# A change to a kernel

A Trainium2 kernel in raw Bass. Each change is traced through the code before it is run; then its result is given, and at the end why.

## The inputs

From the reference program:

~~~python
D_MODEL = 2048
BATCH = 1
SEQ = 256
DEPTH = 2
N_MIXERS = 4
WIDTH = D_MODEL
EPS = 1e-6
CONV_WIDTH = 31
HG_HEAD_DIM = 128
HG_HEADS = WIDTH // HG_HEAD_DIM
HG_CHUNK = 64
DA_HEAD_DIM = 128
DA_HEADS = WIDTH // (2 * DA_HEAD_DIM)
DA_V_DIM = 2 * DA_HEAD_DIM
ROPE_THETA = 500000.0
ROPE_DIM = DA_HEAD_DIM // 4
Q_BLOCK = 128
FN_GROUPS = 8
FN_GROUP_DIM = WIDTH // FN_GROUPS
N_CONV = len(range(0, DEPTH, N_MIXERS))
N_HGRN = len(range(1, DEPTH, N_MIXERS))
N_DIFF = len(range(2, DEPTH, N_MIXERS))
N_FNET = len(range(3, DEPTH, N_MIXERS))
DEPTH_2 = 1
NUM_MIXERS = 2
ATT_HEAD_DIM = 64
ATT_Q_HEADS = D_MODEL // ATT_HEAD_DIM
ATT_KV_HEADS = ATT_Q_HEADS // 8
ATT_GROUP = ATT_Q_HEADS // ATT_KV_HEADS
WINDOW = 128
ATT_BLOCK = WINDOW
ROPE_THETA_2 = 10000.0
QKV_WIDTH = (ATT_Q_HEADS + 2 * ATT_KV_HEADS) * ATT_HEAD_DIM
SSM_D_INNER = 2 * D_MODEL
SSM_HEAD_DIM = 64
SSM_HEADS = SSM_D_INNER // SSM_HEAD_DIM
SSM_GROUPS = 8
SSM_HEADS_PER_GROUP = SSM_HEADS // SSM_GROUPS
def setup_inputs(seed=0):
    out = dict(first_inputs(seed))
    for name, value in second_inputs(seed + 1).items():
        if name != "x":
            out[name + "_2"] = value
    return out
def setup_inputs(seed=0):
    import zlib
    import numpy as np
    out = dict(_drawn_inputs(seed))
    spreads = {}
    factors = {'conv_norm': 3.629,
     'conv_dw_b': 2.884,
     'conv_ln_g': 4.503,
     'conv_ln_b': 5.29,
     'hgrn_o_norm': 5.939,
     'mixer_norm_2': 8.0,
     'ffn_norm_2': 6.002,
     'attn_q_norm_2': 8.0,
     'attn_k_norm_2': 8.0,
     'attn_sinks_2': 41.104}
    for name, (base, spread) in spreads.items():
        noise = np.random.default_rng([zlib.crc32(name.encode()), seed]).standard_normal(out[name].shape)
        drawn = base * np.exp(spread * noise) if base else spread * noise
        out[name] = jnp.asarray(drawn.astype(out[name].dtype))
    for name, factor in factors.items():
        out[name] = (out[name] * factor).astype(out[name].dtype)
    return out
~~~

## The kernel

This version passes the check below. Parts that the changes do not touch are left out, as marked.

~~~python
from contextlib import ExitStack
import numpy as np
import concourse.bass as bass
from concourse import mybir
F32 = mybir.dt.float32
F32R = mybir.dt.float32r
I32 = mybir.dt.int32
ACT = mybir.ActivationFunctionType
ALU = mybir.AluOpType
AX = mybir.AxisListType
P = 128
D = 2048
S = 256
TB = S // P
KT = D // P
GC = 512
CK = 2
CPG = KT // CK
SLOTS = 4
EPS = 1e-6
# ... lines 21 to 25 left out
HPG = GC // P
HD = 64
QH = D // HD
KVH = QH // 8
D_FF = 5632
FKT = D_FF // P
FJ = D_FF // GC
FCH = FKT // CK
# ... lines 34 to 39 stand in the diff
    def __init__(self, iters, per_iter, chunk0, pair0, uses0, chunks=CPG, lead=0):
        self.chunk0, self.pair0, self.uses0 = chunk0, pair0, uses0
        assert iters == 1 or per_iter % 2 == 0
        self.uses_per = [sum(self.pair(k) == p for k in range(per_iter)) for p in range(2)]
        head = [(k, c) for cs in (range(chunks - 4), (chunks - 4, chunks - 3), (chunks - 2, chunks - 1))
                for k in range(lead) for c in cs]
        self.seq = head + [(k, c) for k in range(lead, per_iter) for c in range(chunks)]
        self.last = {k: i for i, (k, c) in enumerate(self.seq) if c == chunks - 1}
# ... lines 48 to 54 left out
    def done(self, j, k):
        return self.base(j) + self.last[k] + 1
    def use(self, j, k):
        return self.uses0[self.pair(k)] + j * self.uses_per[self.pair(k)] + k // 2
    def end(self, k):
        return self.last[k] + 1
# ... lines 61 to 70 left out
def is_first(j):
    return isinstance(j, int) and j == 0
class Hooks(dict):
    def put(self, tick, step):
        self.setdefault(tick, []).append(step)
        return self
    def later(self, ticks):
        return Hooks({t - ticks: steps for t, steps in self.items() if t >= ticks})
    def with_(self, other):
        for t, steps in other.items():
            self.setdefault(t, []).extend(steps)
        return self
def build(nc, t, out):
    ph = phases()
    ctx = ExitStack()
    with ctx:
        def sb(stack, name, shape, dt=F32):
            return stack.enter_context(nc.sbuf_tensor(name, shape, dt))
        def sem(name):
            return ctx.enter_context(nc.semaphore(name))
        raw = sb(ctx, "raw", [P, SLOTS, CK, GC])
        w_hi = sb(ctx, "w_hi", [P, SLOTS, CK, GC], F32R)
        w_lo = sb(ctx, "w_lo", [P, SLOTS, CK, GC], F32R)
        x = sb(ctx, "x", [P, TB, D])
        h_hi = sb(ctx, "h_hi", [P, KT, S], F32R)
        h_lo = sb(ctx, "h_lo", [P, KT, S], F32R)
# ... lines 97 to 103 stand in the diff
        none = sb(ctx, "none", [P, 2])
        mix = ExitStack()
        y_hi = sb(mix, "y_hi", [P, KT, S], F32R)
        ones = sb(mix, "ones", [P, P])
        lmask = sb(mix, "lmask", [P, len(LEVELS), P], I32)
        wmask = sb(mix, "wmask", [P, 3 * P])
        inv_freq = sb(mix, "inv_freq", [P, HD // 2])
        onorm = sb(mix, "onorm", [P, P])
        qkn = sb(mix, "qkn", [P, 2, HD])
# ... lines 113 to 118 stand in the diff
        vpad = sb(conv_s, "vpad", [P, KT, VP])
        cy = sb(conv_s, "cy", [P, KT, S])
        szt = sb(conv_s, "szt", [P, KT, S])
        atok = sb(conv_s, "atok", [P, TB, GC])
        sg = sb(conv_s, "sg", [P, TB, GC])
        rows = cy[0:ROWS, 0:8, :].rearrange("p a b -> p (a b)")
        ln_std = sb(conv_s, "ln_std", [P, S])
# ... lines 126 to 134 left out
        qT = sb(hs, "qT", [P, HPG, S])
        kf = sb(hs, "kf", [P, HPG, S])
        kb = sb(hs, "kb", [P, HPG, S])
        Bc = sb(hs, "Bc", [P, HPG, S])
        Xc = sb(hs, "Xc", [P, HPG, S])
        E = sb(hs, "E", [P, 2, 2, HPG, S])
        ST = sb(hs, "ST", [P, 2, HPG, 2, P])
        ssh = sb(hs, "ssh", [P, 3, 2 * HPG])
# ... lines 143 to 161 left out
        mix.close()
        f_hi = sb(ctx, "f_hi", [P, FKT, S], F32R)
        f_lo = sb(ctx, "f_lo", [P, FKT, S], F32R)
        acc = ctx.enter_context(nc.psum_tensor("acc", [P, 2, TB, GC], F32))
        T = ctx.enter_context(nc.psum_tensor("T", [P, 4, 512], F32))
        T01 = T[:, 0:2, :]
        T23 = T[:, 2:4, :]
        raw_in = [sem(f"raw_in{s}") for s in range(SLOTS)]
        hi_ready, split_ready, chunk_used = sem("hi_ready"), sem("split_ready"), sem("chunk_used")
        pair_free = [sem("pair_free0"), sem("pair_free1")]
        small_in, table_in, x_in = sem("small_in"), sem("table_in"), [sem(f"x_in{k}") for k in range(4)]
        const_ready, feat_T, feat_ready = sem("const_ready"), sem("feat_T"), sem("feat_ready")
        lb_diff, lb_ready = sem("lb_diff"), sem("lb_ready")
        x_done = sem("x_done")
        n_sq, n_ms, n_std, n_rstd, n_T, n_hi, n_lo = (sem(f"norm_{s}") for s in ("sq", "ms", "std", "rstd", "T", "hi", "lo"))
# ... lines 177 to 184 stand in the diff
            sem(f"att_{s}") for s in ("cs", "ang", "ev", "sq", "ss", "std", "rope", "T", "cp"))
        a_s, a_sm, a_m, a_p, a_sink, a_pt, a_ptc, a_o, a_y, a_yT, a_hi, a_lo = (
            sem(f"att_{s}") for s in ("s", "sm", "m", "p", "sink", "pt", "ptc", "o", "y", "yT", "yhi", "ylo"))
        f_g, f_y, f_T, f_h, f_l = (sem(f"ffn_{s}") for s in ("g", "y", "T", "hi", "lo"))
        out_ready, out_done = sem("out_ready"), sem("out_done")
        def rounded(ap):
            return ap.bitcast(F32)
        def flat(ap):
            return ap.rearrange("p a b -> p (a b)")
        def group_columns(k):
            return slice(k * GC, (k + 1) * GC)
        def slots(base, i):
            return base + i, i % SLOTS, base * (16 // SLOTS) + 16 * (i // SLOTS + 1)
        block = ctx.enter_context(nc.Block())
        @block.sync
        def _(sp):
# ... lines 201 to 203 left out
            def stream(name, j, source):
                base = ph[name].base(j)
                for i, (k, c) in enumerate(ph[name].seq):
# ... lines 207 to 210 left out
                    sp.dma_start(raw[:, slot, :, :], W[c * CK * P:(c + 1) * CK * P, bass.ds(col, GC)]
                                 .rearrange("(k p) n -> p k n", p=P)).then_inc(raw_in[slot], 16)
            W = t["conv_w_in"][0]
            ab = lambda j: stream("conv_ab", j, lambda k: (W, k * D + j * GC))
# ... lines 215 to 217 left out
            stream("conv_z", 0, lambda k: (W, 2 * D + k * GC))
            stream("conv_out", 0, lambda k: (t["conv_w_out"][0], k * GC))
            with sp.Fori(0, 4) as j:
                stream("hgrn", j, lambda k: (t["hgrn_w_in"][0], k * D + j * GC))
            stream("hgrn_z", 0, lambda k: (t["hgrn_w_in"][0], 4 * D + k * GC))
            stream("hgrn_out", 0, lambda k: (t["hgrn_w_out"][0], k * GC))
            stream("kv_q", 0, lambda k: (t["attn_w_qkv_2"][0], (k - 1) * GC if k else D))
            stream("att_out", 0, lambda k: (t["attn_w_o_2"][0], k * GC))
            with sp.Fori(0, FJ) as j:
                stream("gate_up", j, lambda k: (t[("ffn_w_gate_2", "ffn_w_up_2")[k]][0], j * GC))
            stream("down", 0, lambda k: (t["ffn_w_down_2"][0], k * GC))
            for k in range(4):
                sp.wait_ge(out_ready, k + 1)
                sp.dma_start(out.rearrange("a (b p) d -> p (a b) d", p=P)[:, :, group_columns(k)],
                             x[:, :, group_columns(k)]).then_inc(out_done, 16)
# ... lines 233 to 239 stand in the diff
                pool.wait_ge(c_a, j + 1)
                pool.wait_ge(c_sg, j + 1)
                nc.gpsimd.tensor_tensor(atok[:, :, :], atok[:, :, :], sg[:, :, :], ALU.mult).then_inc(c_v, 1)
            for n in range(ph["conv_out"].chunk0):
                pool.wait_ge(hi_ready, n + 1)
                slot = n % SLOTS
                nc.gpsimd.tensor_tensor(w_lo[:, slot, :, :], raw[:, slot, :, :], rounded(w_hi[:, slot, :, :]),
                                        ALU.subtract).then_inc(split_ready, 1)
# ... lines 248 to 250 left out
        def _(pe):
            def transposes(dst, src, done):
                for q in range(4):
                    for tb in range(TB):
                        at = (q % 2) * S + tb * P
                        last = nc.tensor.transpose(dst[:, q // 2, at:at + P], src[:, tb, q * P:(q + 1) * P], ident[:, :])
                last.then_inc(done, 1)
            def stream(name, j, hi, lo, hooks=None, need=None):
                p = ph[name]
                base = p.base(j)
                for i, (k, c) in enumerate(p.seq):
# ... lines 262 to 267 left out
                    for kk in range(CK):
                        for tb in range(TB):
                            kt = c * CK + kk
                            o, a = acc[:, p.pair(k), tb, :], slice(tb * P, (tb + 1) * P)
                            nc.tensor.matmul(o, hi[:, kt, a], w_hi[:, slot, kk, :], start=kt == 0, stop=False)
                            nc.tensor.matmul(o, hi[:, kt, a], w_lo[:, slot, kk, :], start=False, stop=False)
                            last = nc.tensor.matmul(o, lo[:, kt, a], w_hi[:, slot, kk, :], start=False,
                                                    stop=kt == p.chunks * CK - 1)
                    last.then_inc(chunk_used, 1)
                    for f in (hooks or {}).get(i, ()):
                        f()
            def x_turn(s, k, free=None):
# ... lines 280 to 289 left out
                transposes(T23 if s == 0 and k % 2 else T01, x[:, :, group_columns(k)], n_T)
            def x_turns(name, s, free):
                at = Hooks()
                for k in range(4):
                    at.put(ph[name].end(k) + (4 if ph[name].last[k] == ph[name].last.get(0, 0) + 2 else 2),
# ... lines 295 to 299 left out
            for kt in range(KT):
                last = nc.tensor.transpose(T[:, 2 + kt // 8, (kt % 8) * ROWS:(kt % 8 + 1) * ROWS],
                                           rows[:, kt * P:(kt + 1) * P], ident[0:ROWS, 0:ROWS])
            last.then_inc(feat_T, 1)
# ... lines 304 to 306 left out
            def v_turn(j):
                pe.wait_ge(c_v, j + 1)
                if not is_first(j):
                    pe.wait_ge(c_pad, 2 * j)
                transposes(T01, atok, c_T)
            def ab(j):
                if is_first(j):
                    stream("conv_ab", j, h_hi, h_lo, Hooks().put(0, lambda: x_turn(0, 2)).put(1, lambda: x_turn(0, 3)), normed(0))
                else:
                    stream("conv_ab", j, h_hi, h_lo, Hooks().put(5, lambda: v_turn(j - 1)))
# ... lines 317 to 320 left out
            def z_turn(k):
# ... lines 322 to 326 left out
                transposes(T01, sg, c_zT)
            def mean():
                for half in range(2):
                    pe.wait_ge(c_tap, 3 * GROUP_TAPS + (half + 1) * HALF_TAPS)
                    for kt in (range(14), range(14, KT))[half]:
                        last = nc.tensor.matmul(T[:, 2, 0:S], ones[:, :], cy[:, kt, :], start=kt == 0, stop=kt == KT - 1)
                last.then_inc(c_mean, 1)
            def variance():
                for q in range(4):
                    pe.wait_ge(c_sq, q + 1)
                    for i in range(4):
                        last = nc.tensor.matmul(T[:, 3, 0:S], ones[:, :],
                                                (atok, sg)[q % 2].rearrange("p a (b c) -> p (a b) c", c=S)[:, i, :],
                                                start=q == 0 and i == 0, stop=q == 3 and i == 3)
                    last.then_inc(c_var, 1)
            at = Hooks().put(5, lambda: v_turn(3))
            for k in range(3):
                at.put(8 * k + 12, lambda k=k: z_turn(k))
            stream("conv_z", 0, h_hi, h_lo, at)
            z_turn(3)
            mean()
            variance()
            stream("conv_out", 0, y_hi, y_lo, x_turns("conv_out", 1, (c_zc, 8)), lambda c: pe.wait_ge(c_lo, c // 2 + 1))
# ... lines 350 to 356 stand in the diff
            def level(j, l):
                pe.wait_ge(g_G, 9 * j + l + 1)
                if l:
                    pe.wait_ge(g_S, 9 * j + l)
                e = E[:, l % 2, :, :, :]
                for h in range(HPG):
                    for b in range(2):
# ... lines 364 to 371 stand in the diff
                for h in range(HPG):
                    v = lambda s: vtok[:, s, h * P:(h + 1) * P]
                    for tb in range(TB):
                        o = T[:, tb, h * P:(h + 1) * P]
                        nc.tensor.matmul(o, ST[:, 1, h, tb, :], v(tb), start=True, stop=False)
                        last = nc.tensor.matmul(o, ST[:, 0, h, 1 - tb, :], v(1 - tb), start=False, stop=True)
                last.then_inc(g_av, 1)
            def process(j):
                at = Hooks().put(0, lambda: turn(j, 0, qtok)).put(1, lambda: turn(j, 1, aftok)).put(3, lambda: turn(j, 2, abtok))
# ... lines 381 to 383 left out
            def qaai(j):
                if is_first(j):
# ... lines 386 to 403 left out
            def k_turn():
                pe.wait_ge(a_rp, 1)
                for h in range(KVH):
                    for tb in range(TB):
                        last = nc.tensor.transpose(T[:, h // 2, (h % 2) * S + tb * P:(h % 2) * S + tb * P + P],
                                                   kdup[:, tb, h, :, :].rearrange("p a b -> p (a b)"), ident[:, :])
                last.then_inc(a_T, 1)
            def q_turn(g):
# ... lines 412 to 415 left out
                transposes(T01, ar, a_T)
            def scores(g, half):
# ... lines 418 to 422 left out
                for h in range(4 * half, 4 * half + 4):
                    r = slice(HD * (h % 2), HD * (h % 2) + HD)
                    nc.tensor.matmul(T[:, h % 4, 0:P], aqT[r, h // 2, 0:P], kT[r, g, 0:P], start=True, stop=True)
                    nc.tensor.matmul(T[:, h % 4, P:3 * P], aqT[r, h // 2, P:S], kT[r, g, :], start=True,
                                     stop=True).then_inc(a_s, 1)
            def turn_p(g, i):
                for h in (2 * i, 2 * i + 1):
# ... lines 430 to 434 left out
                    for b in range(3):
                        last = nc.tensor.transpose(T[:, h % 2, b * P:(b + 1) * P], sm[:, h, b * P:(b + 1) * P], ident[:, :])
                    last.then_inc(a_pt, 1)
            def mix_v(g, i):
                for h in (2 * i, 2 * i + 1):
                    pe.wait_ge(a_ptc, 8 * g + h + 1)
                    v = lambda tb: kvtok[:, tb, S + g * HD:S + (g + 1) * HD]
                    o = lambda tb: T[:, 2 + tb, h * HD:(h + 1) * HD]
# ... lines 443 to 448 left out
            at = Hooks().put(14, k_turn)
# ... lines 450 to 462 left out
            def f_turn(j):
                pe.wait_ge(f_y, j + 1)
                if not is_first(j):
                    pe.wait_ge(f_l, 2 * j)
                transposes(T01, fg, f_T)
            def gu(j):
                if is_first(j):
                    stream("gate_up", j, h_hi, h_lo, x_turns("att_out", 3, None).later(32), normed(3))
                else:
                    stream("gate_up", j, h_hi, h_lo, Hooks().put(3, lambda: f_turn(j - 1)))
# ... lines 473 to 476 left out
            stream("down", 0, f_hi, f_lo, Hooks().put(3, lambda: f_turn(FJ - 1)),
                   lambda c: pe.wait_ge(f_l, 2 * (c // 2 + 1)))
        @block.scalar
        def _(act):
            A = nc.scalar.activation
# ... lines 482 to 497 left out
            def stream(name, j, hooks=None):
                base = ph[name].base(j)
                for i in range(len(ph[name].seq)):
# ... lines 501 to 504 left out
                    A(w_hi[:, slot, :, :], raw[:, slot, :, :], ACT.Copy).then_inc(hi_ready, 1)
                    for f in (hooks or {}).get(i, ()):
                        f()
            def evacuate(name, j, k, norm, dst, func=ACT.Copy, done=None):
                act.wait_ge(n_rstd, norm + 1)
                act.wait_ge(chunk_used, ph[name].done(j, k))
                for tb in range(TB):
                    A(dst[:, tb, :], acc[:, ph[name].pair(k), tb, :], func, scale=rs[:, norm, tb:tb + 1]).then_inc(pair_free[ph[name].pair(k)], 1)
                nc.scalar.drain().then_inc(done, 1)
            def x_hi(s, k):
                act.wait_ge(n_T, 4 * s + k + 1)
                bank = 2 * (k % 2) if s == 0 else 0
                for q in range(4):
                    kt = 4 * k + q
                    last = A(h_hi[:, kt, :], T[:, bank + q // 2, (q % 2) * S:(q % 2 + 1) * S], ACT.Copy,
                             scale=feat[:, kt, R_NORM0 + s:R_NORM0 + s + 1])
                last.then_inc(n_hi, 1)
            def x_squares(s, k):
                if s == 0:
                    act.wait_ge(x_in[k], 16)
                else:
                    act.wait_ge(x_done, 4 * (s - 1) + k + 1)
                nc.scalar.drain()
                for tb in range(TB):
                    last = A(fg[:, tb, :], x[:, tb, group_columns(k)], ACT.Square, accum_out=ssq[:, tb, k:k + 1])
# ... lines 530 to 536 stand in the diff
                at = Hooks()
                for k in range(4):
                    e = ph[name].end(k)
                    at.put(e + 3, lambda k=k: x_squares(s, k)).put(e + 4, lambda k=k: x_hi(s, k))
                return at.put(ph[name].end(3) + 5, lambda: x_std(s))
            act.wait_ge(feat_T, 1)
            for b in range(2):
                A(feat[:, 8 * b:8 * b + 8, :].rearrange("p a b -> p (a b)"), T[:, 2 + b, 0:8 * ROWS], ACT.Copy).then_inc(feat_ready, 1)
            act.wait_ge(feat_ready, 2)
            def bounds_out():
                act.wait_ge(lb_diff, 2)
                for d in range(2):
                    A(lbt[:, d, 1, :], lbt[:, d, 0, :], ACT.Sigmoid, scale=-1.0)
                    A(lbt[:, d, 0, :], lbt[:, d, 0, :], ACT.Sigmoid).then_inc(lb_ready, 1)
            def pad_copy(j):
                act.wait_ge(c_T, j + 1)
                for b in range(2):
                    A(vpad[:, bass.ds(4 * j + 2 * b, 2), PAD:PAD + S], T[:, b, :].rearrange("p (a b) -> p a b", a=2),
                      ACT.Copy).then_inc(c_pad, 1)
            def v_steps(j):
                return Hooks().put(2, lambda: b_out(j)).put(6, lambda: pad_copy(j))
            def a_out(j):
                if not is_first(j):
                    act.wait_ge(c_T, j)
                evacuate("conv_ab", j, 0, 0, atok, ACT.Copy, c_a)
            def b_out(j):
                evacuate("conv_ab", j, 1, 0, sg, ACT.Sigmoid, c_sg)
            def ab(j):
                at = Hooks()
                if is_first(j):
# ... lines 567 to 580 left out
            def z_copy(k):
                act.wait_ge(c_zT, k + 1)
                for b in range(2):
                    A(szt[:, 4 * k + 2 * b:4 * k + 2 * b + 2, :].rearrange("p a b -> p (a b)"), T[:, b, :],
                      ACT.Copy).then_inc(c_zc, 1)
# ... lines 586 to 589 left out
            def layer_norm():
                z_out(3)
                z_copy(3)
                for q in range(4):
# ... lines 594 to 596 left out
                    A(flat((atok, sg)[q % 2]), flat(cy[:, 4 * q:4 * q + 4, :]), ACT.Square).then_inc(c_sq, 1)
                act.wait_ge(c_var, 4)
                A(ln_std[:, :], T[:, 3, 0:S], ACT.Sqrt, bias=eps[:, 0:1]).then_inc(c_std, 1)
# ... lines 600 to 602 left out
            def ln_act(q):
                act.wait_ge(c_n, q + 1)
                for kt in range(4 * q, 4 * q + 4):
                    last = A(cy[:, kt, :], cy[:, kt, :], ACT.Silu, scale=feat[:, kt, R_LNG:R_LNG + 1], bias=feat[:, kt, R_LNB:R_LNB + 1])
                last.then_inc(c_act, 1)
            def ln_hi(q):
                act.wait_ge(c_g, q + 1)
                A(y_hi[:, 4 * q:4 * q + 4, :], cy[:, 4 * q:4 * q + 4, :], ACT.Copy).then_inc(c_hi, 1)
            at = Hooks().put(3, layer_norm).put(4, lambda: ln_hi(1)).put(4, lambda: ln_act(2)).put(5, lambda: ln_hi(2))
            at.put(5, lambda: ln_act(3)).put(6, lambda: ln_hi(3))
            stream("conv_out", 0, at.with_(x_norm("conv_out", 1)))
            def raw_out(j, k, dst):
                if not is_first(j):
                    if k < 3:
                        act.wait_ge(g_T, 3 * (j - 1) + k + 1)
                    else:
                        act.wait_ge(g_av, j)
                evacuate("hgrn", j, k, 1, dst, ACT.Copy, g_raw)
            def q_copy(j):
                act.wait_ge(g_T, 3 * j + 1)
                if not is_first(j):
                    act.wait_ge(g_mm, 9 * j)
                A(flat(qT[:, :, :]), flat(T01), ACT.Copy).then_inc(g_act, 1)
            def gates(j, d):
                act.wait_ge(g_T, 3 * j + 2 + d)
                if not is_first(j):
                    act.wait_ge(g_on, j)
                s = Bc[:, :, :] if d == 0 else E[:, 1, 0, :, :]
# ... lines 631 to 640 stand in the diff
                A(e, e, ACT.Exp).then_inc(g_E, 1)
            def take(j, l):
# ... lines 643 to 649 stand in the diff
                A(flat(E[:, 1, 1, :, :]), flat(T01), ACT.Square).then_inc(g_o, 1)
            def o_std(j):
                act.wait_ge(g_ss, j + 1)
# ... lines 653 to 660 stand in the diff
                return at.put(30, lambda: o_out(j)).put(31, lambda: o_std(j))
            def qaai(j):
                at = x_norm("conv_out", 1).later(32) if is_first(j) else Hooks().put(0, lambda: raw_out(j - 1, 3, vtok)).with_(process(j - 1))
                for k, dst in enumerate((qtok, aftok, abtok)):
                    at.put(8 * k + 10, lambda k=k, dst=dst: raw_out(j, k, dst))
                stream("hgrn", j, at)
            qaai(0)
# ... lines 668 to 674 left out
            def hz_hi(k):
                act.wait_ge(g_yT, k + 1)
                for b in range(2):
                    A(flat(y_hi[:, 4 * k + 2 * b:4 * k + 2 * b + 2, :]), T[:, 2 + b, :], ACT.Copy).then_inc(g_hi, 1)
            at = Hooks().put(0, lambda: raw_out(3, 3, vtok)).with_(process(3))
# ... lines 680 to 682 left out
            def sines():
                act.wait_ge(a_ang, 1)
                A(cs[:, 0, :, :].rearrange("p a b -> p (a b)"), ang[:, 0, :, :].rearrange("p a b -> p (a b)"), ACT.Sin)
                A(cs[:, 1, :, :].rearrange("p a b -> p (a b)"), ang[:, 1, :, :].rearrange("p a b -> p (a b)"), ACT.Sin).then_inc(a_cs, 1)
            stream("hgrn_out", 0, at.later(32).with_(x_norm("hgrn_out", 2)).put(16, sines))
            def q_out(g):
# ... lines 689 to 691 left out
                evacuate("kv_q", 0, g + 1, 2, src, ACT.Copy, a_ev)
                w = KVH * HD if g < 0 else GC
                A(asq[:, :, 0:w], src[:, :, 0:w], ACT.Square).then_inc(a_sq, 1)
            def q_std(g):
                act.wait_ge(a_ss, g + 2)
                w = 2 * KVH if g < 0 else 16
                A(ast[:, 1, 0:w], ast[:, 0, 0:w], ACT.Sqrt, scale=1.0 / HD, bias=eps[:, 0:1]).then_inc(a_std, 1)
            def qk_copy(g):
                act.wait_ge(a_T, g + 2)
                dst = kT if g < 0 else aqT
                for b in range(2):
                    A(flat(dst[:, 2 * b:2 * b + 2, :]), T[:, b, :], ACT.Copy).then_inc(a_cp, 1)
            def exps(g, h0, h1):
                act.wait_ge(a_m, g + 1)
                for h in range(h0, h1):
                    A(sm[:, h, 0:P], sm[:, h, 0:P], ACT.Exp, bias=ast[:, 2, h:h + 1], accum_out=ast[:, 4, h:h + 1])
                    A(sm[:, h, P:3 * P], sm[:, h, P:3 * P], ACT.Exp, bias=ast[:, 2, 8 + h:9 + h],
                      accum_out=ast[:, 4, 8 + h:9 + h]).then_inc(a_p, 1)
                if h1 == 8:
                    A(ast[:, 5, :], ast[:, 3, :], ACT.Exp)
                    nc.scalar.drain().then_inc(a_sink, 1)
            def p_copy(g, i):
                for h in (2 * i, 2 * i + 1):
# ... lines 715 to 717 left out
                    A(PT[:, h % 2, :], T[:, h % 2, 0:3 * P], ACT.Copy).then_inc(a_ptc, 1)
            def y_out_hi(g):
                act.wait_ge(a_yT, g + 1)
                for b in range(2):
                    A(flat(y_hi[:, 4 * g + 2 * b:4 * g + 2 * b + 2, :]), T[:, 2 + b, :], ACT.Copy).then_inc(a_hi, 1)
            at = Hooks()
# ... lines 724 to 741 left out
            def g_out(j):
                if not is_first(j):
                    act.wait_ge(f_T, j)
                evacuate("gate_up", j, 0, 3, fg, ACT.Silu, f_g)
            def f_hi_out(j):
                act.wait_ge(f_T, j + 1)
                for b in range(2):
                    A(f_hi[:, bass.ds(4 * j + 2 * b, 2), :], T[:, b, :].rearrange("p (a b) -> p a b", a=2),
                      ACT.Copy).then_inc(f_h, 1)
            def gu(j):
                at = x_norm("att_out", 3).later(32) if is_first(j) else Hooks().put(5, lambda: f_hi_out(j - 1))
# ... lines 753 to 757 left out
            stream("down", 0, Hooks().put(5, lambda: f_hi_out(FJ - 1)))
        @block.vector
        def _(dve):
            V = nc.vector
            TT = nc.vector.tensor_tensor
            STT = nc.vector.scalar_tensor_tensor
            def settle():
                return nc.vector.drain()
            def stream(name, j, hooks=None):
                base = ph[name].base(j)
                for i in range(len(ph[name].seq)):
                    n, slot, _ = slots(base, i)
                    dve.wait_ge(hi_ready, n + 1)
                    TT(w_lo[:, slot, :, :], raw[:, slot, :, :], rounded(w_hi[:, slot, :, :]), ALU.subtract).then_inc(split_ready, 1)
                    for f in (hooks or {}).get(i, ()):
                        f()
            def low(dst, src, hi, done):
                TT(dst, src, rounded(hi), ALU.subtract).then_inc(done, 1)
            def x_lo(s, k):
                dve.wait_ge(n_hi, 4 * s + k + 1)
                bank = 2 * (k % 2) if s == 0 else 0
                for q in range(4):
                    kt = 4 * k + q
                    last = STT(out=h_lo[:, kt, :], in0=T[:, bank + q // 2, (q % 2) * S:(q % 2 + 1) * S],
                               scalar=feat[:, kt, R_NORM0 + s:R_NORM0 + s + 1], in1=rounded(h_hi[:, kt, :]),
                               op0=ALU.mult, op1=ALU.subtract)
                last.then_inc(n_lo, 1)
            def residual(name, k):
                dve.wait_ge(chunk_used, ph[name].done(0, k))
                for tb in range(TB):
                    TT(x[:, tb, group_columns(k)], acc[:, ph[name].pair(k), tb, :], x[:, tb, group_columns(k)],
                       ALU.add).then_inc(pair_free[ph[name].pair(k)], 1)
                settle().then_inc(out_ready if name == "down" else x_done, 1)
            def x_sums(s):
                dve.wait_ge(n_sq, 4 * (s + 1))
                V.tensor_reduce(rms[:, 0, :], ssq[:, :, :], AX.X, ALU.add).then_inc(n_ms, 1)
            def x_rstd(s):
                dve.wait_ge(n_std, s + 1)
                V.reciprocal(rs[:, s, :], rms[:, 1, :]).then_inc(n_rstd, 1)
            def x_norm(name, s):
                at = Hooks()
# ... lines 799 to 802 left out
            def taps(j):
                for i in range(GROUP_TAPS):
                    half, tap, q = i // HALF_TAPS, i % HALF_TAPS // 2, i % 2
                    kt = bass.ds(4 * j + 2 * half + q, 1)
                    v = flat(vpad[:, kt, tap:tap + S])
                    w = flat(feat[:, kt, tap:tap + 1])
                    y = T[:, 2 + half, q * S:(q + 1) * S]
                    if i == 0:
                        dve.wait_ge(c_pad, 2 * (j + 1))
                    if tap == 0:
                        V.tensor_scalar(y, v, w, flat(feat[:, kt, R_DWB:R_DWB + 1]), ALU.mult, ALU.add).then_inc(c_tap, 1)
                        continue
                    dve.wait_ge(c_tap, j * GROUP_TAPS + i - 1)
                    STT(out=flat(cy[:, kt, :]) if tap == TAPS - 1 else y, in0=v, scalar=w, in1=y, op0=ALU.mult,
                        op1=ALU.add).then_inc(c_tap, 1)
            def bounds_in():
                for d, (r0, r1) in enumerate(((R_F0, R_F1), (R_B0, R_B1))):
                    TT(lbt[:, d, 0, :], feat[:, :, r1], feat[:, :, r0], ALU.subtract).then_inc(lb_diff, 1)
# ... lines 821 to 830 left out
            def layer_norm():
                settle()
                dve.wait_ge(c_mean, 1)
                for q in range(4):
                    TT(block_of(q), block_of(q), T[:, 2, 0:S].unsqueeze(1).to_broadcast([P, 4, S]), ALU.subtract).then_inc(c_d, 1)
                dve.wait_ge(c_std, 1)
                V.reciprocal(ln_rstd[:, :], ln_std[:, :])
                settle()
                for q in range(4):
                    TT(block_of(q), block_of(q), ln_rstd[:, :].unsqueeze(1).to_broadcast([P, 4, S]), ALU.mult).then_inc(c_n, 1)
# ... lines 841 to 844 left out
            def ln_gate(q):
                dve.wait_ge(c_zc, 8)
                dve.wait_ge(c_act, q + 1)
                TT(block_of(q), block_of(q), szt[:, 4 * q:4 * q + 4, :], ALU.mult).then_inc(c_g, 1)
            def ln_lo(q):
                dve.wait_ge(c_hi, q + 1)
                low(y_lo[:, 4 * q:4 * q + 4, :], block_of(q), y_hi[:, 4 * q:4 * q + 4, :], c_lo)
            at = Hooks().put(3, layer_norm).put(4, lambda: ln_lo(1)).put(4, lambda: ln_gate(2)).put(5, lambda: ln_lo(2))
            at.put(5, lambda: ln_gate(3)).put(6, lambda: ln_lo(3))
# ... lines 854 to 879 stand in the diff
                return v[:, :, 0, :], v[:, :, 1, :]
            def bounds(c):
                n = HPG * S // (2 * c)
                f = halves(Bc[:, :, :], c)[0][:, :, c - 1:c]
                b = halves(Xc[:, :, :], c)[1][:, :, 0:1]
                return f.to_broadcast([P, n, c]), b.to_broadcast([P, n, c])
            def width(l):
                return P if l == 0 else LEVELS[l - 2]
            def diffs(j, l):
                e = E[:, l % 2, :, :, :]
# ... lines 890 to 905 stand in the diff
                if l == 1:
                    settle().then_inc(g_G, 1)
# ... lines 908 to 917 stand in the diff
                dve.wait_ge(g_mm, 9 * j + l + 1)
                ps = flat(T01)
                V.memset(none[:, :], 0.0)
                V.copy_predicated(ST[:, 1, :, :, :].rearrange("p a b c -> p (a b) c"),
                                  lmask[:, l - 2, :].unsqueeze(1).to_broadcast([P, 8, P]),
                                  ps.rearrange("p (a c) -> p a c", c=P)).then_inc(g_S, 1)
            def o_norm(j):
                dve.wait_ge(g_o, 2 * (j + 1))
                V.tensor_reduce(ssh[:, 0, :], E[:, 1, 1, :, :].rearrange("p a (b c) -> p (a b) c", c=P), AX.X, ALU.add).then_inc(g_ss, 1)
            def o_scale(j):
                dve.wait_ge(g_std, j + 1)
                V.reciprocal(ssh[:, 2, :], ssh[:, 1, :])
                settle()
                e = E[:, 1, 0, :, :].rearrange("p a (b c) -> p (a b) c", c=P)
                TT(e, e, ssh[:, 2, :].unsqueeze(2).to_broadcast([P, 8, P]), ALU.mult)
                settle()
# ... lines 934 to 942 stand in the diff
                        at.put(11 + 2 * l, lambda l=l: diffs(j, l + 1))
                at.put(29, lambda: take(j, 8))
                return at.put(30, lambda: o_norm(j)).put(31, lambda: o_scale(j))
            def qaai(j):
                stream("hgrn", j, x_norm("conv_out", 1).later(32) if is_first(j) else process(j - 1))
            qaai(0)
# ... lines 949 to 951 left out
            def gate(k):
                dve.wait_ge(g_on, k + 1)
                dve.wait_ge(g_z, k + 1)
                TT(sz[:, :, :], sz[:, :, :], o_all[:, k, :, :], ALU.mult).then_inc(g_y, 1)
            def z_lo(k):
                for b in range(2):
                    dve.wait_ge(g_hi, 2 * k + b + 1)
                    kk = slice(4 * k + 2 * b, 4 * k + 2 * b + 2)
                    low(flat(hy_lo[:, kk, :]), T[:, 2 + b, :], flat(y_hi[:, kk, :]), g_lo)
# ... lines 961 to 964 left out
            def angles():
                V.tensor_copy(posf[:, :], posi[:, :])
                settle()
                for tb in range(TB):
                    V.tensor_scalar(ang[:, 2, tb, :], inv_freq[:, :], posf[:, tb:tb + 1], None, ALU.mult)
                settle()
# ... lines 971 to 975 left out
                for i, shift in enumerate((np.pi / 2, 0.0)):
                    a = ang[:, i, :, :].rearrange("p a b -> p (a b)")
                    turns = cs[:, i, :, :].rearrange("p a b -> p (a b)")
                    V.tensor_scalar(turns, a2, 1 / TWO_PI, shift / TWO_PI, ALU.mult, ALU.add)
                    settle()
                    V.tensor_scalar(turns, turns, magic, None, ALU.add)
                    settle()
                    V.tensor_scalar(turns, turns, magic, None, ALU.subtract)
                    settle()
                    STT(out=a, in0=turns, scalar=-c1, in1=a2, op0=ALU.mult, op1=ALU.add)
                    settle()
                    STT(out=a, in0=turns, scalar=-c2, in1=a, op0=ALU.mult, op1=ALU.add)
                    settle()
                    STT(out=a, in0=turns, scalar=-c3, in1=a, op0=ALU.mult, op1=ALU.add)
                    settle()
                    V.tensor_scalar(a, a, shift, None, ALU.add)
                    settle()
                    V.tensor_scalar(a, a, 3.1415925, -3.1415925, ALU.min, ALU.max)
                settle().then_inc(a_ang, 1)
            def rotations():
                dve.wait_ge(a_cs, 1)
                H2 = HD // 2
                for w in range(2):
                    for i, (f, half) in enumerate(((0, 0), (0, 1), (1, 1), (1, 0))):
                        TT(rot[:, w, i, :, :], cs[:, f, :, :],
                           qkn[:, w, half * H2:(half + 1) * H2].unsqueeze(1).to_broadcast([P, TB, H2]), ALU.mult)
                settle()
            stream("hgrn_out", 0, at.later(32).with_(x_norm("hgrn_out", 2)).put(15, angles).put(18, rotations))
            def sums(g):
                dve.wait_ge(a_sq, g + 2)
                nh = KVH if g < 0 else 8
                V.tensor_reduce(ast[:, 0, 0:TB * nh].rearrange("p (a b) -> p a b", a=TB),
                                asq[:, :, 0:nh * HD].rearrange("p a (b c) -> p a b c", c=HD), AX.X, ALU.add).then_inc(a_ss, 1)
            def rope(g):
# ... lines 1010 to 1013 left out
                V.reciprocal(ast[:, 8, 0:TB * nh], ast[:, 1, 0:TB * nh])
                settle()
                TT(src, src, ast[:, 8, 0:TB * nh].rearrange("p (a b) -> p a b", a=TB).unsqueeze(3).to_broadcast([P, TB, nh, HD]), ALU.mult)
                if g > 0:
                    dve.wait_ge(a_T, g + 1)
                settle()
# ... lines 1020 to 1024 left out
                TT(d1, x1, r[0], ALU.mult)
                TT(d2, x2, r[1], ALU.mult)
                TT(t1, x2, r[2], ALU.mult)
                TT(t2, x1, r[3], ALU.mult)
                settle()
                TT(d1, d1, t1, ALU.subtract)
                TT(d2, d2, t2, ALU.add)
                if g < 0:
                    settle()
                    for tb in range(TB):
                        V.tensor_copy(kdup[:, tb, :, 1, :], kdup[:, tb, :, 0, :])
                settle().then_inc(a_rp, 1)
            def masked(g, half):
                for h in range(4 * half, 4 * half + 4):
# ... lines 1039 to 1041 left out
                    STT(out=sm[:, h, :], in0=T[:, h % 4, 0:3 * P], scalar=HD ** -0.5, in1=wmask[:, :],
                        op0=ALU.mult, op1=ALU.add).then_inc(a_sm, 1)
            def maxima(g):
                if g:
                    dve.wait_ge(a_sink, g)
                settle()
                V.tensor_reduce(ast[:, 2, 0:8], sm[:, :, 0:P], AX.X, ALU.max)
                V.tensor_reduce(ast[:, 2, 8:16], sm[:, :, P:3 * P], AX.X, ALU.max)
                settle()
                sk = sinks[:, 8 * g:8 * g + 8].unsqueeze(1).to_broadcast([P, 2, 8])
                m = ast[:, 2, :].rearrange("p (a b) -> p a b", a=2)
                TT(m, m, sk, ALU.max)
                settle()
                TT(ast[:, 3, :].rearrange("p (a b) -> p a b", a=2), sk, m, ALU.subtract)
                V.tensor_scalar(ast[:, 2, :], ast[:, 2, :], -1.0, None, ALU.mult)
                settle().then_inc(a_m, 1)
            def finish(g):
# ... lines 1059 to 1062 left out
                TT(ast[:, 7, :], ast[:, 4, :], ast[:, 5, :], ALU.add)
                settle()
                V.reciprocal(ast[:, 6, :], ast[:, 7, :])
                settle()
                TT(ay[:, :, :].rearrange("p a (b c) -> p (a b) c", c=HD), T23.rearrange("p a (b c) -> p (a b) c", c=HD),
                   ast[:, 6, :].unsqueeze(2).to_broadcast([P, 16, HD]), ALU.mult).then_inc(a_y, 1)
            def y_low(g):
                for b in range(2):
                    dve.wait_ge(a_hi, 2 * g + b + 1)
                    kk = slice(4 * g + 2 * b, 4 * g + 2 * b + 2)
                    low(flat(hy_lo[:, kk, :]), T[:, 2 + b, :], flat(y_hi[:, kk, :]), a_lo)
            at = Hooks()
# ... lines 1075 to 1084 left out
            def u_out(j):
                dve.wait_ge(f_g, j + 1)
                dve.wait_ge(chunk_used, ph["gate_up"].done(j, 1))
                for tb in range(TB):
                    STT(out=fg[:, tb, :], in0=acc[:, ph["gate_up"].pair(1), tb, :], scalar=rs[:, 3, tb:tb + 1], in1=fg[:, tb, :],
                        op0=ALU.mult, op1=ALU.mult).then_inc(pair_free[ph["gate_up"].pair(1)], 1)
                settle().then_inc(f_y, 1)
            def f_lo_out(j):
                for b in range(2):
                    dve.wait_ge(f_h, 2 * j + b + 1)
                    kk = bass.ds(4 * j + 2 * b, 2)
# ... lines 1096 to 1134 left out
~~~

## The check

Each version is built for the chip and then run in the instruction-level simulator with its race detector on. The run must end, and the outputs must be finite and agree with the reference within bounds. A version can fail by a data race, a semaphore race, a deadlock, NaN or inf, wrong values, a read of memory that it has not written, or a refusal by the build. The simulator fills memory that was never written with NaN and refuses most reads of bytes that still belong to an earlier tile.

## Change 1, to the kernel above

~~~diff
--- before.py
+++ after.py
@@ -34,6 +34,7 @@
 LEVELS = [64, 32, 16, 8, 4, 2, 1]
 TWO_PI = 2 * np.pi
 LN_MIN = 2.0 ** -64
+ACT_TAKES = 4
 (R_DWB, R_LNG, R_LNB, R_NORM0, R_NORM1, R_NORM2, R_NORM3, R_F0, R_F1, R_B0, R_B1) = range(TAPS, TAPS + 11)
 ROWS = TAPS + 11
 class Phase:
@@ -97,7 +98,7 @@
         fg = sb(ctx, "fg", [P, TB, GC])
         ident = sb(ctx, "ident", [P, P])
         feat = sb(ctx, "feat", [P, KT, ROWS])
-        eps = sb(ctx, "eps", [P, 1])
+        eps = sb(ctx, "eps", [P, 2])
         ssq = sb(ctx, "ssq", [P, TB, 4])
         rms = sb(ctx, "rms", [P, 2, TB])
         rs = sb(ctx, "rs", [P, 4, TB])
@@ -113,6 +114,7 @@
         sinks = sb(mix, "sinks", [P, QH])
         posi = sb(mix, "posi", [P, TB], I32)
         lbt = sb(mix, "lbt", [P, 2, 2, KT])
+        lbj = sb(mix, "lbj", [P, 2, 2, HPG])
         cs = sb(mix, "cs", [P, 2, TB, HD // 2])
         conv_s = ExitStack()
         y_lo = sb(conv_s, "y_lo", [P, KT, S], F32R)
@@ -177,8 +179,8 @@
         c_a, c_sg, c_v, c_T, c_pad, c_tap = (sem(f"conv_{s}") for s in ("a", "sg", "v", "T", "pad", "tap"))
         c_z, c_zT, c_zc, c_mean, c_d, c_sq, c_var, c_std, c_n, c_act, c_g, c_hi, c_lo = (
             sem(f"ln_{s}") for s in ("z", "zT", "zc", "mean", "d", "sq", "var", "std", "n", "act", "g", "hi", "lo"))
-        g_raw, g_T, g_act, g_aff, g_D, g_E, g_G, g_mm, g_S = (
-            sem(f"hgrn_{s}") for s in ("raw", "T", "act", "aff", "D", "E", "G", "mm", "S"))
+        g_raw, g_T, g_act, g_lb, g_diag, g_D, g_E, g_G, g_mm, g_S = (
+            sem(f"hgrn_{s}") for s in ("raw", "T", "act", "lb", "diag", "D", "E", "G", "mm", "S"))
         g_av, g_o, g_ss, g_std, g_on, g_z, g_y, g_yT, g_hi, g_lo = (
             sem(f"hgrn_{s}") for s in ("av", "o", "ss", "std", "on", "z", "y", "yT", "yhi", "ylo"))
         a_cs, a_ang, a_ev, a_sq, a_ss, a_std, a_rp, a_T, a_cp = (
@@ -233,7 +235,8 @@
             sp.wait_ge(out_done, 64)
         @block.gpsimd
         def _(pool):
-            nc.gpsimd.memset(eps[:, :], EPS).then_inc(const_ready, 1)
+            nc.gpsimd.memset(eps[:, 0:1], EPS).then_inc(const_ready, 1)
+            nc.gpsimd.memset(eps[:, 1:2], LN_MIN).then_inc(const_ready, 1)
             nc.gpsimd.memset(ones[:, :], 1.0 / D).then_inc(const_ready, 1)
             nc.gpsimd.memset(vpad[:, :, :], 0.0).then_inc(const_ready, 1)
             def v_out(j):
@@ -350,7 +353,7 @@
             def turn(j, i, src):
                 pe.wait_ge(g_raw, 4 * j + i + 1)
                 if i == 2:
-                    pe.wait_ge(g_act, 5 * j + 1)
+                    pe.wait_ge(g_act, 7 * j + 1)
                 elif i == 0 and not is_first(j):
                     pe.wait_ge(g_o, 2 * j)
                 transposes(T23 if i == 1 else T01, src, g_T)
@@ -364,8 +367,8 @@
                         o = T[:, h // 2, (h % 2) * S + b * P:(h % 2) * S + b * P + P]
                         sl = slice(b * P, (b + 1) * P)
                         tl = slice((1 - b) * P, (2 - b) * P) if l == 0 else sl
-                        q = qT[:, h, tl] if l == 1 else e[:, 1, h, tl]
-                        last = nc.tensor.matmul(o, e[:, 0, h, sl], q, start=True, stop=True)
+                        g, q = (e[:, 1, h, sl], qT[:, h, tl]) if l == 1 else (e[:, 0, h, sl], e[:, 1, h, tl])
+                        last = nc.tensor.matmul(o, g, q, start=True, stop=True)
                 last.then_inc(g_mm, 1)
             def av(j):
                 pe.wait_ge(g_S, 9 * j + 9)
@@ -530,7 +533,7 @@
                 last.then_inc(n_sq, 1)
             def x_std(s):
                 if s == 0:
-                    act.wait_ge(const_ready, 3)
+                    act.wait_ge(const_ready, 4)
                 act.wait_ge(n_ms, s + 1)
                 A(rms[:, 1, :], rms[:, 0, :], ACT.Sqrt, scale=1.0 / D, bias=eps[:, 0:1]).then_inc(n_std, 1)
             def x_norm(name, s):
@@ -631,10 +634,19 @@
                 a = (T23, T01)[d]
                 A(flat(s), flat(a), ACT.Sigmoid)
                 A(flat((kf, kb)[d][:, :, :]), flat(a), ACT.Sigmoid, scale=-1.0).then_inc(g_act, 1)
-            def ln(j, d):
-                act.wait_ge(g_aff, 2 * j + d + 1)
+            def ln_f(j, d):
+                act.wait_ge(g_lb, j + 1)
+                act.wait_ge(g_act, 7 * j + 3)
                 s = Bc[:, :, :] if d == 0 else E[:, 1, 0, :, :]
-                A(flat(s), flat(s), ACT.Ln).then_inc(g_act, 1)
+                for h in range(HPG):
+                    last = A(s[:, h, :], s[:, h, :], ACT.Ln, scale=lbj[:, d, 1, h:h + 1], bias=lbj[:, d, 0, h:h + 1])
+                last.then_inc(g_act, 1)
+            def ln_k(j, d):
+                act.wait_ge(g_diag, j + 1)
+                k = (kf, kb)[d]
+                for h in range(HPG):
+                    last = A(k[:, h, :], k[:, h, :], ACT.Ln, scale=lbj[:, d, 1, h:h + 1], bias=eps[:, 1:2])
+                last.then_inc(g_act, 1)
             def exp(j, l):
                 act.wait_ge(g_D, 8 * j + max(l, 1))
                 e = E[:, l % 2, :, :, :].rearrange("p a b c -> p (a b c)")
@@ -643,7 +655,15 @@
                 act.wait_ge(g_mm, 9 * j + l + 1)
                 if l == 0 and not is_first(j):
                     act.wait_ge(g_av, j)
-                A(ST[:, l, :, :, :].rearrange("p a b c -> p (a b c)"), flat(T01), ACT.Copy).then_inc(g_S, 1)
+                if l < 2:
+                    A(ST[:, l, :, :, :].rearrange("p a b c -> p (a b c)"), flat(T01), ACT.Copy).then_inc(g_S, 1)
+                    return
+                c = LEVELS[l - 2]
+                for i in range(P // c):
+                    r, o = slice(i * c, (i + 1) * c), (i ^ 1) * c
+                    last = A(ST[r, 1, :, :, o:o + c].rearrange("p a b c -> p (a b) c"),
+                             flat(T01[r, :, :]).rearrange("p (a c) -> p a c", c=P)[:, :, o:o + c], ACT.Copy)
+                last.then_inc(g_S, 1)
             def o_out(j):
                 act.wait_ge(g_av, j + 1)
                 A(flat(E[:, 1, 0, :, :]), flat(T01), ACT.Copy).then_inc(g_o, 1)
@@ -653,8 +673,10 @@
                 A(ssh[:, 1, :], ssh[:, 0, :], ACT.Sqrt, scale=1.0 / P, bias=eps[:, 0:1]).then_inc(g_std, 1)
             def process(j):
                 at = Hooks().put(3, lambda: q_copy(j)).put(4, lambda: gates(j, 0)).put(6, lambda: gates(j, 1))
-                at.put(6, lambda: ln(j, 0)).put(8, lambda: ln(j, 1)).put(10, lambda: exp(j, 0))
-                for l in range(2):
+                for d in range(2):
+                    at.put(6 + d, lambda d=d: ln_f(j, d)).put(8 + d, lambda d=d: ln_k(j, d))
+                at.put(10, lambda: exp(j, 0))
+                for l in range(ACT_TAKES):
                     at.put(13 + 2 * l, lambda l=l: take(j, l))
                 for l in range(2, 9):
                     at.put(11 + 2 * l, lambda l=l: exp(j, l))
@@ -854,26 +876,34 @@
             dve.wait_ge(split_ready, ph["conv_out"].chunk0)
             stream("conv_out", 0, at.with_(x_norm("conv_out", 1)))
             dve.wait_ge(lb_ready, 2)
+            V.tensor_scalar(lbt[:, :, 0, :], lbt[:, :, 0, :], LN_MIN, None, ALU.max)
+            settle()
             dve.wait_ge(table_in, 16 * 8)
-            def affine(j, d):
-                dve.wait_ge(g_act, 5 * j + (2, 3)[d])
-                k = (kf, kb)[d]
-                s = Bc if d == 0 else E[:, 1, 0, :, :]
+            def bounds_of(j):
+                if not is_first(j):
+                    dve.wait_ge(g_act, 7 * j)
+                V.tensor_copy(lbj[:, :, :, :], lbt[:, :, :, bass.ds(4 * j, 4)]).then_inc(g_lb, 1)
+            def diagonal(j):
+                dve.wait_ge(g_act, 7 * j + 3)
                 for h in range(HPG):
-                    lb = lbt[:, d, 0, bass.ds(4 * j + h, 1)]
-                    ob = lbt[:, d, 1, bass.ds(4 * j + h, 1)]
-                    V.tensor_scalar(s[:, h, :], s[:, h, :], ob, lb, ALU.mult, ALU.add)
-                    V.tensor_scalar(k[:, h, :], k[:, h, :], ob, None, ALU.mult)
-                settle()
-                s = s[:, :, :].rearrange("p a b -> p (a b)")
-                V.tensor_scalar(s, s, LN_MIN, None, ALU.max).then_inc(g_aff, 1)
+                    V.tensor_scalar(E[:, 1, 1, h, :], kf[:, h, :], lbj[:, 0, 1, h:h + 1], None, ALU.mult)
+                settle()
+                for h in range(HPG):
+                    last = STT(out=E[:, 1, 1, h, :], in0=kb[:, h, :], scalar=lbj[:, 1, 1, h:h + 1],
+                               in1=E[:, 1, 1, h, :], op0=ALU.mult, op1=ALU.add)
+                last.then_inc(g_diag, 1)
             def scans(j):
-                dve.wait_ge(g_act, 5 * j + 5)
+                dve.wait_ge(g_act, 7 * j + 5)
                 lf = E[:, 1, 0, :, :]
                 for h in range(HPG):
                     V.tensor_tensor_scan(Bc[:, h, :], Bc[:, h, :], Bc[:, h, :], 0.0, ALU.add, ALU.bypass)
                     V.tensor_tensor_scan(Xc[:, h, 1:S], lf[:, h, 0:S - 1], lf[:, h, 0:S - 1], 0.0, ALU.add, ALU.bypass)
                 V.memset(Xc[:, :, 0:1], 0.0)
+                settle()
+            def keys(j):
+                dve.wait_ge(g_act, 7 * j + 7)
+                TT(kf[:, :, :], kf[:, :, :], Bc[:, :, :], ALU.subtract)
+                TT(kb[:, :, :], kb[:, :, :], Xc[:, :, :], ALU.add)
                 settle()
             def halves(a, c):
                 v = a.rearrange("p h (b two c) -> p (h b) two c", two=2, c=c)
@@ -890,16 +920,15 @@
                 if l >= 2:
                     dve.wait_ge(g_mm, 9 * j + l - 1)
                 if l == 1:
-                    TT(e[:, 0, :, :], kf[:, :, :], kb[:, :, :], ALU.add)
                     return
                 c = width(l)
                 rf, rb = bounds(c)
-                fl, fr = halves(Bc[:, :, :], c)
-                bl, br = halves(Xc[:, :, :], c)
+                fr, bl = halves(Bc[:, :, :], c)[1], halves(Xc[:, :, :], c)[0]
+                kl, kr = halves(kf[:, :, :], c)[0], halves(kb[:, :, :], c)[1]
                 gl, gr = halves(e[:, 0, :, :], c)
                 ql, qr = halves(e[:, 1, :, :], c)
-                TT(gl, rf, fl, ALU.subtract)
-                TT(gr, br, rb, ALU.subtract)
+                TT(gl, rf, kl, ALU.add)
+                TT(gr, kr, rb, ALU.subtract)
                 TT(ql, rb, bl, ALU.subtract)
                 TT(qr, fr, rf, ALU.subtract).then_inc(g_D, 1)
             def weigh(j, l):
@@ -908,10 +937,6 @@
                     return
                 e = E[:, l % 2, :, :, :]
                 dve.wait_ge(g_E, 8 * j + max(l, 1))
-                c = width(l)
-                gl, gr = halves(e[:, 0, :, :], c)
-                TT(gl, gl, halves(kf[:, :, :], c)[0], ALU.mult)
-                TT(gr, gr, halves(kb[:, :, :], c)[1], ALU.mult)
                 TT(e[:, 1, :, :], e[:, 1, :, :], qT[:, :, :], ALU.mult).then_inc(g_G, 1)
             def take(j, l):
                 settle()
@@ -934,9 +959,9 @@
                 TT(o_all[:, bass.ds(j, 1), :, :].rearrange("p z a (b c) -> p (z a b) c", c=P), e,
                    onorm[:, :].unsqueeze(1).to_broadcast([P, 8, P]), ALU.mult).then_inc(g_on, 1)
             def process(j):
-                at = Hooks().put(5, lambda: affine(j, 0)).put(7, lambda: affine(j, 1)).put(9, lambda: scans(j)).put(9, lambda: diffs(j, 0))
+                at = Hooks().put(2, lambda: bounds_of(j)).put(7, lambda: diagonal(j)).put(9, lambda: scans(j)).put(9, lambda: keys(j)).put(9, lambda: diffs(j, 0))
                 for l in range(9):
-                    if l > 2:
+                    if l > ACT_TAKES:
                         at.put(11 + 2 * l, lambda l=l: take(j, l - 1))
                     at.put(11 + 2 * l, lambda l=l: weigh(j, l))
                     if l < 8:
~~~

### Trace

1. The diff, in order.
- `ACT_TAKES = 4`.
- `eps` grows to [P,2].
- New SBUF tensor `lbj` [P,2,2,4].
- Semaphores: `g_aff` goes, `g_lb` and `g_diag` come.
- Pool: two memsets for `eps`, so `const_ready` gains one increment.
- PE `turn`: the wait becomes `7 * j + 1`. PE `level`: l=1 uses `e[:, 1]` against `qT`.
- ACT `x_std` waits for 4.
- ACT: `ln` becomes `ln_f` and `ln_k`, with scale and bias from `lbj` and `eps`.
- ACT `take` handles l=2,3 by partition blocks; hook ticks change.
- DVE: `lbt` is clamped; `affine` is replaced by `bounds_of`, `diagonal` and `keys`. `diffs` uses kf/kb as log keys, `weigh` loses two multiplies, and takes start at l=4.

2. Names and space. The unpack has ten targets and ten strings. `lbj` adds 64 bytes per partition of data and `eps` 4, so growth is small. One more semaphore is used. The printed lines hold no remaining use of `g_aff`.

3. Constants. Pool increments `const_ready` for eps column 0, column 1, ones and vpad: total 4. ACT waits for 4 in `x_std(0)`, long before `ln_k` reads `eps[:, 1:2]` or `pad_copy` writes vpad. Any other wait on `const_ready` would lie in left-out lines.

4. `g_act` count per j. q_copy gives 7j+1 (tick 3), gates(0) 7j+2 (tick 4), and gates(1) 7j+3 then ln_f(0) 7j+4 (tick 6). ln_f(1) gives 7j+5 (tick 7), ln_k(0) 7j+6 (tick 8), ln_k(1) 7j+7 (tick 9). At tick 6 gates(1) is put before ln_f(0), so ACT's own wait at 7j+3 can be met. For j=3 the values run 22 to 28. `turn` i=2 waits 7j+1, which is q_copy. All increments come from ACT.

5. `lbj` across engines. `bounds_of(j)` waits `g_act` 7j, so every ACT reader of the former trip is done. Its copy then increments `g_lb`, and `ln_f` waits `g_lb` j+1. The source `lbt` was clamped and drained after `lb_ready` 2. All four heads come from `bass.ds(4 * j, 4)`, the same columns as before.

6. Does DVE read `lbj` in `diagonal` with no order after its own copy? The Trainium skill's Vector page warns that a same-engine read-after-write needs a semaphore or an intervening operation. `g_act` 7j+3 precedes ln_f, so it carries no `g_lb`. However, the copy is at tick 2 and `diagonal` at tick 7, and the DVE stream subtracts chunks 3 to 7 in between. hi_ready of chunk 7 comes from ACT refilling chunk 3's slot. That refill needs chunk 3 used, which needs `split_ready` from the DVE subtract issued after the copy. The exact ACT and PE wait lines of `stream` are left out. No exposed read is found.

7. `diagonal`. It waits for both sigmoids, then writes E[:,1,1] = kf·ob0, drains, and adds kb·ob1. The old contents came from ACT's Square of the prior trip; `o_norm` waited for that, and the gates waited `g_on`. `g_diag` follows the last STT. ACT's in-place `ln_k` waits `g_diag`, so it cannot overwrite kf or kb while they are read.

8. Does anything overwrite E[:,1,1] before PE reads it at l=1? scans read E[:,1,0]; diffs(0) and exp(0) touch E[:,0]; diffs(1) returns; diffs(2) is E[:,0]; diffs(3) waits `g_mm` 9j+2, which is level 1 done. PE waits `g_G` 9j+2, raised by the drain in weigh(1). The buffer survives until its reader.

9. scans wait 7j+5: both Ln results are there. The scans and memset drain, then `keys` waits 7j+7 and updates kf and kb in place, then drains before diffs(0). DVE at tick 9 waits on ACT tick 9; ACT tick 8 waits on DVE tick 7; DVE tick 7 waits on ACT tick 6; ACT tick 6 waits on DVE tick 2. The ticks never wait forward, so no cycle appears.

10. Arithmetic. Old forward weight: exp(rf−B)·kf·ob. New: exp(rf + ln(kf·ob+2^-64) − B). Old backward: exp(X−rb)·kb·ob. New: exp(ln(kb·ob+2^-64) + X − rb). These match. Logs are at most about zero and rf−B is at most zero on the left half, so exp does not overflow. A saturated gate gives k=0 and ln(2^-64) ≈ −44.4, finite. The clamp now sits on lb; f = lb + ob·sigmoid stays at least 2^-64. Rounding of the logs is of the same scale as the existing differences of Bc. Every quarter of e is still written: gl, gr, ql, qr.

11. The l=1 product. Stationary E[:,1,1,h,sl] and moving qT[:,h,tl] with tl=sl give the diagonal (kf·ob+kb·ob)·q, as before. Off-diagonal entries are replaced by levels 2 to 8.

12. ACT `take`, l=2. c=64: i=0 takes rows 0–63, columns 64–127; i=1 takes rows 64–127, columns 0–63. l=3, c=32: rows 32–63 take columns 0–31, rows 96–127 take columns 64–95, and so on. Starts are 0, 32, 64 and 96, and the smallest block is 32 partitions. Source column h·256+b·128 matches the (h,b) order of ST's eight blocks. That is the sibling block the level computes. The lmask contents are not printed; the tree of levels calls for exactly this pattern.

13. Handover of takes. ACT does 0..3 at ticks 13, 15, 17, 19. DVE does 4..7 at ticks 21, 23, 25, 27 (`l > 4`, take l−1) and 8 at 29. That is nine increments, matching `av`'s wait 9j+9. ACT take(2) waits `g_mm` 9j+3, and PE level 2 had waited `g_S` 9j+2, so the writes to ST[:,1] are ordered. PE level 3 waits `g_S` 9j+3, so ACT has left banks 0 and 1. DVE take(4) waits `g_mm` 9j+5, behind level 4, behind ACT's 9j+4. The increments of `g_S` by two engines are thus chained through PE.

14. Could ACT's new take block its own exp? At tick 17 take(2) needs weigh(2) (DVE tick 15), which needs exp(2) (ACT tick 15). exp(3) needs diffs(3) (DVE tick 15). Tick 19 repeats this two later. DVE formerly waited on the same PE levels at the same ticks 17 and 19.

15. weigh without the key multiplies: PE reads e[:,0], written by ACT exp. It waits only `g_G`, but DVE waited `g_E` before the multiply that raises it. Transitive, closed. For the next trip, gates overwrite Bc, kf and kb only after `g_on`, behind diffs(8).

16. Forecast. No fault is found. The riskiest new access is ACT's block-wise write of ST[:,1] beside DVE's predicated writes; `pe.wait_ge(g_S, 9 * j + l)` together with the `g_mm` waits closes it. Next is DVE's read of `lbj`, which rests on the chain from chunk 3's `split_ready` to chunk 7's `hi_ready`. A residual doubt lies in left-out waits. The version should pass.

Verdict before the run: it passes the check (chance of passing: 88 in 100).

### Result

The version passed the check. It also gave the right result on a Trainium2 chip.

## Why change 1 passed

A near version failed with a data race:

~~~text
RaceCondition: Single-core race (core 0)
READ(Bc) without proper synchronization with prior op WRITE(Bc) which is Activation instruction #315, but this READ is only synchronized with Activation instructions through #313.
Prior Instruction I-9954 : ACT Activation wait:S[hgrn_T]>=2 out=[dt.float32@Bc_set:[[1024, 128], [1, 1024]]] in=[dt.float32@T_set+1024:[[2048, 128], [1, 1024]], 0, 1, 0] func=ActivationFunctionType.Sigmoid 
[cut]
~~~

From that version to this one:

~~~diff
--- before.py
+++ after.py
@@ -637,4 +637,5 @@
             def ln_f(j, d):
                 act.wait_ge(g_lb, j + 1)
+                act.wait_ge(g_act, 7 * j + 3)
                 s = Bc[:, :, :] if d == 0 else E[:, 1, 0, :, :]
                 for h in range(HPG):
~~~

ACT now reads `Bc` after writing it, with no other engine's step on `Bc` in between. `gates(j, 0)` puts a Sigmoid into `Bc`, and `ln_f(j, 0)` takes the Ln of it in place. Before the change, DVE's `affine` stood between them: it waited for `g_act` and raised `g_aff`, and the old `ln` waited for `g_aff`. The change removes that pair. `g_lb` does not replace it: in the first trip `bounds_of` has no `g_act` wait, and in later trips it waits only for 7j, which is the previous trip's total.

What keeps it right is `act.wait_ge(g_act, 7 * j + 3)`. The kf Sigmoid that follows the `Bc` write raises 7j+2, and the kb Sigmoid raises 7j+3, so both gate buffers have landed. `ln_k` is covered through `g_diag`, since `diagonal` waits for the same count.

The near version lacks exactly that line. Its message names the prior op: a Sigmoid into `Bc` that reads `T_set+1024`, which is T23, hence d=0, under `hgrn_T` >= 2, the first trip. The reader is not named; it is likely the first Ln of `ln_f(0, 0)`. The rule that decides is the checker's: program order on ACT does not order a read after a write. The Trainium skill's Vector page says the same of the pairs of operations it measured, on VectorE and on ScalarE; this pair is not among them.

The trace in hindsight. The forecast was right, but the deciding access was not traced. Step 4 quotes the line's value only as something that "can be met", a deadlock test. It never says that the wait orders the Sigmoid writes of `Bc` and `E[:, 1, 0]` before the in-place Ln. Step 16 then ranks the `ST[:,1]` write as the riskiest access; the near version's run shows that the `Bc` read was at least as exposed. Its counts hold on recount: 7j+1 to 7j+7, nine `g_S` increments, five subtracts between ticks 2 and 7. Steps 3 and 6 touch left-out waits, and step 12 infers the contents of `lmask`; the pass settles these for the checker, and the chip run gave the right result.

To carry over. When a change removes another engine's step between a write and an in-place read on ScalarE, look for a wait on the writer's own completion count, and check that any new semaphore in its place really lies behind that write.
